# A change to a kernel

A Trainium2 kernel in Tile. Each change is traced through the code before it is run; then its result is given, and at the end why.

## The inputs

From the reference program:

~~~python
D_MODEL = 1024
BATCH = 1
SEQ = 512
DEPTH = 2
D_MIX = 1024
M_HEADS = 4
M_HEAD_DIM = 96
M_WIDTH = M_HEADS * M_HEAD_DIM
M_CHUNK = 128
CONV_WIDTH = 4
A_HEADS = 6
A_NOPE = 64
A_ROPE = 32
A_QK_DIM = A_NOPE + A_ROPE
A_V_DIM = 64
A_WIDTH = A_HEADS * A_V_DIM
A_Q_RANK = 256
A_KV_RANK = 128
ROPE_THETA = 10000.0
Q_BLOCK = 128
C_GROUPS = 4
C_GROUP_DIM = 64
C_WIDTH = C_GROUPS * C_GROUP_DIM
C_CHUNK = 128
IN_SIZES = (M_WIDTH, M_WIDTH, M_WIDTH, M_WIDTH, M_HEADS, M_HEADS,
            A_Q_RANK, A_KV_RANK, A_ROPE, C_WIDTH, C_WIDTH)
D_IN = 4 * M_WIDTH + 2 * M_HEADS + A_Q_RANK + A_KV_RANK + A_ROPE + 2 * C_WIDTH
N_GROUPS = 4
EXPERTS_PER_GROUP = 8
N_EXPERTS = N_GROUPS * EXPERTS_PER_GROUP
TOP_K = 2
D_EXPERT = 256
MOE_BLOCK = 256
EPS = 1e-6
D_MIX_2 = D_MODEL
DN_HEADS = 4
DN_DK = 128
DN_DV = 128
DN_CONV = 4
DN_CHUNK = 64
DN_WIDTH = DN_HEADS * DN_DV
DN_KEY_WIDTH = DN_HEADS * DN_DK
GLA_HEADS = 4
GLA_DK = 64
GLA_DV = 128
GLA_GATE_RANK = 16
GLA_TAU = 16.0
def setup_inputs(seed=0):
    out = dict(first_inputs(seed))
    for name, value in second_inputs(seed + 1).items():
        if name != "x":
            out[name + "_2"] = value
    return out
def setup_inputs(seed=0):
    import zlib
    import numpy as np
    out = dict(_drawn_inputs(seed))
    spreads = {}
    factors = {'m_conv_b': 3.524,
     'a_q_norm': 3.674,
     'a_q_head_norm': 4.794,
     'a_k_head_norm': 3.794,
     'c_v_norm': 7.804,
     'mix_out_norm': 2.816,
     'b_group': 8.0,
     'b_expert': 4.661,
     'gla_gate_b_2': 5.212,
     'dn_norm_g_2': 8.0,
     'gla_norm_g_2': 8.0}
    for name, (base, spread) in spreads.items():
        noise = np.random.default_rng([zlib.crc32(name.encode()), seed]).standard_normal(out[name].shape)
        drawn = base * np.exp(spread * noise) if base else spread * noise
        out[name] = jnp.asarray(drawn.astype(out[name].dtype))
    for name, factor in factors.items():
        out[name] = (out[name] * factor).astype(out[name].dtype)
    return out
~~~

## The kernel

This version passes the check below. Parts that the changes do not touch are left out, as marked.

~~~python
import itertools
import math
from contextlib import ExitStack
import concourse.bass as bass
import concourse.tile as tile
from concourse import mybir
from concourse._compat import with_exitstack
F32 = mybir.dt.float32
F32R = mybir.dt.float32r
BF16 = mybir.dt.bfloat16
I32 = mybir.dt.int32
U8 = mybir.dt.uint8
U32 = mybir.dt.uint32
AF = mybir.ActivationFunctionType
OP = mybir.AluOpType
# ... lines 16 to 18 left out
D = 1024
S = 512
NT = 4
KT = 8
NEG = -1e30
EPS = 1e-6
MH, MD = 4, 96
MW = MH * MD
AH, AQK, AN, AR, AV = 6, 96, 64, 32, 64
AW = AH * AV
CG, CD = 4, 64
NE, DE = 32, 256
# ... lines 31 to 67 left out
class Kernel:
    def __init__(self, ctx, tc, a, out, dbg=None):
# ... lines 70 to 74 left out
        self.cp = ctx.enter_context(tc.tile_pool(name="const", bufs=1))
        self.ps = ctx.enter_context(tc.tile_pool(name="ps", bufs=1, space=PSUM))
        self.dp = ctx.enter_context(tc.tile_pool(name="dp", bufs=1, space=DRAM))
        self.hp = ctx.enter_context(tc.tile_pool(name="hT", bufs=1))
    def acc(self, p=128, n=512, shape=None, dtype=F32):
        return self.ps.tile(shape or [p, n], dtype, tag="acc", name="acc", bufs=3)
    def mx(self, shape, dtype=F32):
        return self.ps.tile(shape, dtype, tag="mx", name="mx", bufs=5)
# ... lines 83 to 86 left out
    def constants_first(self):
        nc, cp = self.nc, self.cp
        self.cos = cp.tile([128, NT, 16], F32, name="cos")
        self.sin = cp.tile([128, NT, 16], F32, name="sin")
        self.ident = cp.tile([128, 128], F32, name="ident")
        self.half = cp.tile([128, 1], F32, name="half")
        self.again = cp.tile([128, 2, KT], F32, name="again")
        with self.tc.tile_pool(name="rope", bufs=1) as tp:
# ... lines 95 to 99 left out
            nc.vector.tensor_scalar(self.ident, ip, 0.0, None, op0=OP.is_equal)
            p = self.mx([128, 16])
            nc.tensor.transpose(p, rows, self.ident[0:16, 0:16])
            nc.vector.tensor_copy(self.again.rearrange("p l k -> p (l k)"), p)
        nc.vector.memset(self.half, -0.5)
    def constants(self):
        nc, cp = self.nc, self.cp
        V = nc.vector
        self.ident_bf = cp.tile([128, 128], BF16, name="ident_bf")
        self.upper = cp.tile([128, 128], F32, name="upper")
        self.supper_bf = cp.tile([128, 128], BF16, name="supper_bf")
        self.ones_bf = cp.tile([128, 128], BF16, name="ones_bf")
        self.ones = cp.tile([128, 128], F32, name="ones")
        self.mask_row = cp.tile([128, 128], BF16, name="mask_row")
        self.mask_col = cp.tile([128, 128], BF16, name="mask_col")
        self.iota = cp.tile([128, 256], F32, name="iota")
        self.tokv = cp.tile([128, NT, 1], F32, name="tokv")
        self.pcol = cp.tile([128, 1], F32, name="pcol")
        self.keyc = cp.tile([128, NE], F32, name="keyc")
        self.tab = cp.tile([NE, 2, NE], F32, name="tab")
        self.lvl = cp.tile([128, 6, 32], U8, name="lvl")
        self.par = cp.tile([128, 2], F32, name="par")
        self.par8 = cp.tile([128, 2], U8, name="par8")
        with self.tc.tile_pool(name="ctmp", bufs=1) as tp:
# ... lines 124 to 128 left out
            V.tensor_copy(self.ident_bf, self.ident)
# ... lines 130 to 164 left out
    def rsqrt(self, pool, src, n, scale, eps, tag):
        nc = self.nc
        if n <= 8:
            t = pool.tile([128, n], F32, name=tag + "_m", tag=tag + "_m")
            nc.vector.tensor_scalar(t, src, scale, eps, op0=OP.mult, op1=OP.add)
            y = pool.tile([128, n], F32, name=tag + "_r", tag=tag + "_r")
            nc.gpsimd.tensor_tensor(y, t, bc(self.half, [128, n]), op=OP.pow)
            return y
        v = pool.tile([128, n], F32, name=tag + "_m", tag=tag + "_m")
        nc.vector.tensor_scalar(v, src, scale, eps, op0=OP.mult, op1=OP.add)
        return self.newton(pool, v, n, tag)
# ... lines 176 to 187 left out
    def transpose_split(self, rows, gain, ks=range(KT)):
        nc = self.nc
        hi, lo = self.split_tiles()
        for k in ks:
            p = self.mx([128, S])
            for t in range(NT):
                nc.tensor.transpose(p[:, t * 128:(t + 1) * 128], rows(t, k), self.ident)
# ... lines 195 to 197 left out
    def split_tiles(self):
        return [self.hp.tile([128, KT, S], F32R, name="hT" + n, tag="hT" + n, bufs=1) for n in ("_hi", "_lo")]
    def transpose_tile(self, hT, t, rows, diag=None):
        nc = self.nc
        hi, lo = hT
        sl = slice(t * 128, (t + 1) * 128)
        for k in range(0, KT, 4):
            p = self.mx([128, 4, 128])
            for j in range(4):
                r = rows[:, (k + j) * 128:(k + j + 1) * 128]
                if diag is None:
                    nc.tensor.transpose(p[:, j], r, self.ident)
                else:
                    nc.tensor.matmul(p[:, j], r, diag, start=True, stop=True)
            nc.scalar.activation(hi[:, k:k + 4, sl], p, AF.Copy)
            nc.vector.tensor_tensor(lo[:, k:k + 4, sl], p, hi[:, k:k + 4, sl].bitcast(F32), op=OP.subtract)
    def stage(self, srcs):
# ... lines 215 to 217 left out
        for k in range(0, KT, m):
            w = self.hp.tile([128, m, n], F32, name="st", tag="st", bufs=2)
# ... lines 220 to 226 left out
    def load_w(self, srcs, gain=None):
        nc = self.nc
        ws, self.staged = self.staged or self.stage(srcs), None
        m, n = ws[0].shape[1:]
        self.turn = 2 - self.turn
        hi, lo = (self.hp.tile([128, KT, n], F32R, name="w" + nm, tag="w%d" % (self.turn + i), bufs=1)
                  for i, nm in enumerate(("_hi", "_lo")))
        for i, w in enumerate(ws):
            sl = slice(m * i, m * i + m)
            if gain is None:
                nc.scalar.activation(hi[:, sl], w, AF.Copy)
                nc.vector.tensor_tensor(lo[:, sl], w, hi[:, sl].bitcast(F32), op=OP.subtract)
                continue
            for j in range(m):
                k = m * i + j
                nc.scalar.activation(hi[:, k], w[:, j], AF.Copy, scale=gain[:, k:k + 1])
                nc.vector.scalar_tensor_tensor(lo[:, k], w[:, j], gain[:, k:k + 1], hi[:, k].bitcast(F32),
                                               op0=OP.mult, op1=OP.subtract)
        return hi, lo
    def mm3(self, out, lhs, rhs, ks=range(KT)):
        lh, ll = lhs
        rh, rl = rhs
        for k in ks:
            self.nc.tensor.matmul(out, lh(k), rh(k), start=(k == ks[0]), stop=False)
            self.nc.tensor.matmul(out, lh(k), rl(k), start=False, stop=False)
            self.nc.tensor.matmul(out, ll(k), rh(k), start=False, stop=(k == ks[-1]))
    def proj_tok(self, hT, w, t, p, c0=0, c1=None, ks=range(KT)):
        hi, lo = hT
        wh, wl = w
        sl = slice(t * 128, (t + 1) * 128)
        c1 = c1 if c1 is not None else wh.shape[2]
        self.mm3(p, (lambda k: hi[:, k, sl], lambda k: lo[:, k, sl]),
                 (lambda k: wh[:, k, c0:c1], lambda k: wl[:, k, c0:c1]), ks)
    def proj_feat(self, hT, w, c0, m, p):
        hi, lo = hT
        wh, wl = w
        self.mm3(p, (lambda k: wh[:, k, c0:c0 + m], lambda k: wl[:, k, c0:c0 + m]),
                 (lambda k: hi[:, k], lambda k: lo[:, k]))
    def conv_silu(self, pool, p, m, w, b, out):
        nc = self.nc
        acc = pool.tile([m, S], F32, name="cv_acc", tag="cv_acc", bufs=2)
        if b is None:
            nc.scalar.activation(acc, p, AF.Copy, scale=w(3))
        else:
            nc.scalar.activation(acc, p, AF.Identity, scale=w(3), bias=b)
        for j in range(1, 4):
            nc.vector.scalar_tensor_tensor(acc[:, j:], p[:, :S - j], w(3 - j), acc[:, j:], op0=OP.mult, op1=OP.add)
        th = pool.tile([m, S], F32, name="cv_th", tag="cv_th", bufs=1)
        nc.scalar.activation(th, acc, AF.Tanh)
        out = acc if out is None else out
        nc.vector.scalar_tensor_tensor(out, th, 1.0, acc, op0=OP.add, op1=OP.mult)
        return out
    def spill(self, x):
        xd = self.dp.tile([S, D], F32, name="xd", tag="xd", bufs=2)
        for t in range(NT):
            self.nc.scalar.dma_start(out=xd[t * 128:(t + 1) * 128], in_=x[:, t])
        return xd
    def open_x(self, name):
        xp = ExitStack()
        pool = xp.enter_context(self.tc.tile_pool(name=name, bufs=1, side="right"))
        return xp, pool.tile([128, NT, D], F32, name="x")
    def load_x(self, x, src, ts=range(NT)):
        for t in ts:
            self.nc.sync.dma_start(out=x[:, t], in_=src[t * 128:(t + 1) * 128])
    def params(self, tp):
        nc, a, cp = self.nc, self.a, self.cp
        names = (("mix_out_norm", KT), ("a_q_norm", 2), ("a_kv_norm", 1), ("ffn_norm", KT), ("gla_gate_b_2", 2),
                 ("dn_norm_g_2", 1), ("gla_norm_g_2", 1))
        n = 2 * sum(k for _, k in names)
        rows = tp.tile([n, 128], F32, name="prows")
        cols = cp.tile([128, n], F32, name="pcols")
        self.col, i = {}, 0
        for nm, k in names:
            nc.sync.dma_start(out=rows[i:i + 2 * k], in_=a[nm].rearrange("l (k p) -> (l k) p", p=128))
            self.col[nm] = cols[:, i:i + 2 * k].rearrange("p (l k) -> p l k", l=2)
            i += 2 * k
        mrows = tp.tile([14, 6 * 128], F32, name="mrows")
        heads = ("a_q_head_norm", "a_k_head_norm")
        for src, r in ((a["m_conv_w"].rearrange("l j c -> (l j) c"), 0), (a["m_conv_b"], 8)):
            nc.sync.dma_start(out=mrows[r:r + src.shape[0]], in_=src)
        for i, nm in enumerate(heads):
            nc.sync.dma_start(out=mrows[10 + 2 * i:12 + 2 * i, 0:AQK], in_=a[nm])
        self.gb = cp.tile([128, 2, 8], F32, name="gb")
        g = a["m_gate_bias"]
        nc.gpsimd.dma_start(out=self.gb, in_=bass.AP(tensor=g.tensor, offset=g.offset, ap=[[0, 128], [1, 16]]))
        p = self.mx([128, n])
        nc.tensor.transpose(p, rows, self.ident[0:n, 0:n])
        nc.vector.tensor_copy(cols, p)
        p = self.mx([128, 6, 14])
        for i in range(6):
            m = 14 if i == 0 else 10
            nc.tensor.transpose(p[:, i, 0:m], mrows[0:m, i * 128:(i + 1) * 128], self.ident[0:m, 0:m])
        self.cw = cp.tile([128, 6, 10], F32, name="cw")
        nc.vector.tensor_scalar(self.cw, p[:, :, 0:10], 0.5, None, op0=OP.mult)
        self.hgc = cp.tile([AQK, 2, 2], F32, name="hgc")
        nc.vector.memset(self.hgc, 1.0)
        nc.vector.tensor_copy(self.hgc[0:AN].rearrange("p i l -> p (i l)"), p[0:AN, 0, 10:14])
        nc.vector.tensor_scalar(self.hgc[:, 0], self.hgc[:, 0], AQK ** -0.5, None, op0=OP.mult)
    def stage_mix(self, l):
        return self.stage([self.a["w_in"][l][:, 1536:1792]])
    def stage_hybrid(self, l):
        w_in = self.a["w_in_2"][l]
        return self.stage([w_in[:, 3592:3608], w_in[:, 2048:2056]])
    def mix_layer(self, l, x, xp, xd):
        nc, a, tc = self.nc, self.a, self.tc
# ... lines 332 to 349 stand in the diff
                with tc.tile_pool(name="prm", bufs=1) as tp:
                    self.params(tp)
                self.constants()
            if xd is None:
                xd = self.spill(x)
            xp.close()
            yst = ExitStack()
            yp = yst.enter_context(tc.tile_pool(name=f"y{l}", bufs=1))
            y = yp.tile([128, NT, D], F32, name="y")
            with ExitStack() as s2:
                lp = s2.enter_context(tc.tile_pool(name=f"ml{l}", bufs=1))
                with ExitStack() as s3:
                    sp = s3.enter_context(tc.tile_pool(name=f"mla{l}", bufs=1))
                    cx = s3.enter_context(tc.tile_pool(name=f"cv{l}", bufs=1))
                    gt = lp.tile([128, NT, 8], F32, name="gt")
                    A = self.mla_in(l, mp, sp, hT, w_in, gt, w0)
                    self.mla_heads(l, sp, A)
                    self.mla_attention(l, sp, A, y)
                    M = self.mlstm_qk(l, mp, lp, cx, hT, w_in)
                with ExitStack() as s3:
                    cp = s3.enter_context(tc.tile_pool(name=f"mlc{l}", bufs=1))
                    sp = s3.enter_context(tc.tile_pool(name=f"sg{l}", bufs=1))
                    M["gt"] = gt
# ... lines 373 to 385 stand in the diff
            rp = wst.enter_context(tc.tile_pool(name="rt%d" % l, bufs=1, side="right"))
            R = self.router_load(l, rp)
            wp = wst.enter_context(tc.tile_pool(name="wp%d" % l, bufs=1, side="right"))
            rq = st.enter_context(tc.tile_pool(name=f"rq{l}", bufs=1))
            for c, t, w in self.out_order(a["w_out"][l]):
                if c == 3:
                    self.router_tile(rq, rp, R, x, t, 0)
                p = self.acc(n=256)
                self.proj_tok(yT, w, t, p, ks=ks)
                xs = x[:, t, c * 256:(c + 1) * 256]
                nc.vector.tensor_tensor(xs, p, xs, op=OP.add)
                if c == 3:
                    self.router_tile(rq, rp, R, x, t, 1)
                    self.split_rows(R, yT, x, t)
            W = {p: self.expert_weights(l, p, wp) for p in range(min(NST, NW - 1))}
            if "xa%d" % l in self.dbg:
                nc.sync.dma_start(out=self.dbg["xa%d" % l].rearrange("(t p) d -> p t d", p=128), in_=x)
        return x, xp, wst, (wp, W, R, yT)
    def out_order(self, w_out):
        w = {}
        for c, t in [(c, t) for c in (0, 1) for t in range(NT)] + [(2, 0), (2, 1), (3, 0), (3, 1),
                                                                  (2, 2), (3, 2), (2, 3), (3, 3)]:
            if c not in w:
                w[c] = self.load_w([w_out[:, c * 256:(c + 1) * 256]])
            yield c, t, w[c]
    def head_norm(self, pool, src, y, heads, dh, tag, pre=None, gate=None, half=None):
        nc = self.nc
        sq = pool.tile([128, heads, dh], F32, name="hn_sq", tag="hn_sq", bufs=1)
        ss = pool.tile([128, heads], F32, name="hn_ss", tag="hn_ss", bufs=2)
        for h in range(heads):
            nc.scalar.activation(sq[:, h], src[:, h], AF.Square, accum_out=ss[:, h:h + 1])
        if pre is not None:
            nc.vector.tensor_tensor(ss, ss, pre, op=OP.mult)
            nc.vector.tensor_tensor(ss, ss, pre, op=OP.mult)
        f = self.rsqrt(pool, ss, heads, 1.0 / dh, EPS, "hn%d" % heads)
        if pre is not None:
            nc.vector.scalar_tensor_tensor(f, f, 1.0 if half is None else half, pre, op0=OP.mult, op1=OP.mult)
        elif half is not None:
            nc.vector.tensor_scalar(f, f, half, None, op0=OP.mult)
        if gate is None:
            nc.vector.tensor_tensor(y, src, bc(f[:, :, None], [128, heads, dh]), op=OP.mult)
        else:
            for h in range(heads):
                nc.vector.scalar_tensor_tensor(y[:, h], src[:, h], f[:, h:h + 1], gate[:, h], op0=OP.mult, op1=OP.mult)
    def gating(self, l, mp, sp, hT, w_in, y):
        nc, a = self.nc, self.a
        ws = sp.tile([128, CG, 128], F32, name="ws")
        nc.gpsimd.dma_start(out=ws, in_=a["c_w_s"][l].rearrange("g t s -> t g s"))
        bs = sp.tile([128, CG], F32, name="bs")
        nc.gpsimd.dma_start(out=bs, in_=a["c_b_s"][l].rearrange("g t -> t g"), allow_slow_non_contiguous=True)
        vg = self.row_bcast(sp, a["c_v_norm"][l], 256, "vg")
        wsT = sp.tile([128, CG, 128], F32, name="wsT")
        p = self.mx([128, CG, 128])
        for g in range(CG):
            nc.tensor.transpose(p[:, g], ws[:, g], self.ident)
        nc.vector.tensor_tensor(wsT, p, bc(self.upper[:, None, :], [128, CG, 128]), op=OP.mult)
        uv = [sp.tile([128, NT, 256], F32, name="gu"), sp.tile([128, NT, 256], F32, name="gv")]
        u, v = uv
        ss = sp.tile([128, NT * CG], F32, name="sg_ss")
        for i in (1, 0):
            w = self.load_w([w_in[:, 1960 + 256 * i:2216 + 256 * i]], self.again[:, l])
            for t in range(NT):
                p = self.acc(n=256)
                self.proj_tok(hT, w, t, p)
                self.gelu(sp, p, uv[i][:, t], 256)
                if i:
                    sq = sp.tile([128, CD], F32, name="sg_sq", tag="sg_sq", bufs=1)
                    for g in range(CG):
                        nc.scalar.activation(sq, v[:, t, g * CD:(g + 1) * CD], AF.Square,
                                             accum_out=ss[:, t * CG + g:t * CG + g + 1])
            if i:
                yield
        r = self.rsqrt(sp, ss, NT * CG, 1.0 / CD, EPS, "sgr")
        for t in range(NT):
            vt = v[:, t].rearrange("p (g d) -> p g d", g=CG)
            nc.vector.tensor_tensor(vt, vt, bc(r[:, t * CG:(t + 1) * CG, None], [128, CG, CD]), op=OP.mult)
            nc.vector.tensor_tensor(v[:, t], v[:, t], vg, op=OP.mult)
        h = sp.tile([128, NT, 256], F32, name="sg_h")
        for g in range(CG):
            p = self.mx([128, NT, CD])
# ... lines 466 to 471 left out
    def gelu(self, pool, p, out, n):
# ... lines 473 to 476 left out
        nc.scalar.activation(t, p, AF.Square)
# ... lines 478 to 529 left out
    def mla_in(self, l, mp, sp, hT, w_in, gt, w0):
# ... lines 531 to 538 left out
        ss = sp.tile([128, 2, NT], F32, name="mla_ss")
        gb = self.gb[:, l]
        for c0, n in ((1536, 256), (1792, 168)):
            w = w0 if c0 == 1536 else self.load_w([w_in[:, c0:c0 + n]], self.again[:, l])
# ... lines 543 to 549 left out
        for t in range(NT):
            for i, (c0, n) in enumerate(((0, 256), (256, 128))):
                sq = sp.tile([128, 256], F32, name="mla_sq", tag="mla_sq", bufs=1)
                nc.scalar.activation(sq[:, :n], raw[:, t, c0:c0 + n], AF.Square, accum_out=ss[:, i, t:t + 1])
        rq = self.rsqrt(sp, ss[:, 0], NT, 1.0 / 256, EPS, "mlaq")
        rk = self.rsqrt(sp, ss[:, 1], NT, 1.0 / 128, EPS, "mlak")
        cT = sp.tile([128, 3, S], F32, name="cT")
        for b in range(3):
            p = self.mx([128, S])
            for t in range(NT):
                nc.tensor.transpose(p[:, t * 128:(t + 1) * 128], raw[:, t, b * 128:(b + 1) * 128], self.ident)
# ... lines 561 to 577 left out
    def mla_heads(self, l, sp, A):
# ... lines 579 to 581 left out
        ks = sp.tile([128, NT], F32, name="ks")
        for t in range(NT):
            sq = sp.tile([128, AH, AQK], F32, name="mla_s2", tag="mla_s2", bufs=2)
            nc.scalar.activation(sq, q[:, t], AF.Square)
            nc.vector.tensor_reduce(hs[:, 0, t], sq, axis=AX.X, op=OP.add)
            sq = sp.tile([128, AH, AQK], F32, name="mla_s2", tag="mla_s2", bufs=2)
            nc.scalar.activation(sq[:, :, :AN], kv[:, t, :, :AN], AF.Square)
            nc.vector.tensor_reduce(hs[:, 1, t], sq[:, :, :AN], axis=AX.X, op=OP.add)
            sq = sp.tile([128, AR], F32, name="mla_s3", tag="mla_s3", bufs=2)
            nc.scalar.activation(sq, raw[:, t, 384:416], AF.Square, accum_out=ks[:, t:t + 1])
        nc.vector.tensor_tensor(hs[:, 1], hs[:, 1], bc(ks[:, :, None], [128, NT, AH]), op=OP.add)
        hr = self.rsqrt(sp, hs.rearrange("p a t h -> p (a t h)"), 2 * NT * AH, 1.0 / AQK, EPS, "mlah")
# ... lines 594 to 606 left out
    def mla_attention(self, l, sp, A, y):
# ... lines 608 to 610 left out
        def head(h):
            d = H[h] = dict(T=[])
            for i, (src, g) in enumerate(((q, self.hgc[:, 0, l:l + 1]), (kv, self.hgc[:, 1, l:l + 1]))):
                p = self.mx([AQK, S])
                for t in range(NT):
                    nc.tensor.transpose(p[:, t * 128:(t + 1) * 128], src[:, t, h, 0:AQK], self.ident)
# ... lines 617 to 621 left out
        def probs(h, t):
# ... lines 623 to 630 left out
            nc.scalar.activation(e[:, :n], p, AF.Exp, bias=d["nm"][:, t:t + 1], accum_out=d["rs"][:, t:t + 1])
            d["e", t] = e
        def turn(h, t):
# ... lines 634 to 636 left out
            for j in range(t + 1):
                nc.tensor.transpose(pt[:, j * 128:(j + 1) * 128], e[:, j * 128:(j + 1) * 128], self.ident)
# ... lines 639 to 663 left out
    def mlstm_qk(self, l, mp, lp, cx, hT, w_in):
# ... lines 665 to 668 left out
        for i in range(3):
            w = self.load_w([w_in[:, 256 * i:256 * i + 256]], self.again[:, l])
# ... lines 671 to 683 left out
    def mlstm_v(self, l, mp, lp, hT, w_in, Mx):
# ... lines 685 to 690 left out
        for c0, parts in ((1280, ()), (768, ((0, 192, 0, 0), (192, 64, 2, 0))), (1024, ((0, 32, 2, 64), (32, 96, 3, 0)))):
            if c0 == 768:
                yield
            w = self.load_w([w_in[:, c0:c0 + 256]], self.again[:, l])
# ... lines 695 to 705 left out
    def mlstm_scan(self, sp, Mx, y):
# ... lines 707 to 723 left out
        for t in range(NT):
            sl = slice(t * 128, (t + 1) * 128)
            nc.tensor.matmul(pu[:, sl], ic[:, t], self.ident, start=True, stop=False)
# ... lines 727 to 737 left out
        R = sp.tile([4, 2, S], F32, name="R")
# ... lines 739 to 745 left out
        id4 = self.ident[0:4, 0:4]
# ... lines 747 to 772 left out
        for c in range(NT):
# ... lines 774 to 785 left out
            if c < NT - 1:
                pk = self.mx([128, MH, MD])
                for h in range(MH):
                    nc.tensor.transpose(pk[:, h], qk[1][h][:, sl], self.ident[0:MD, 0:MD])
# ... lines 790 to 830 left out
    def router_load(self, l, rp):
        nc, a = self.nc, self.a
        R = {}
# ... lines 834 to 855 left out
    def router_tile(self, mp, rp, R, x, t, part):
        nc = self.nc
        V = nc.vector
        ks = range(6) if part == 0 else range(6, KT)
        c0, c1 = 128 * ks[0], 128 * (ks[-1] + 1)
        if part == 0:
            R["xt"] = mp.tile([128, KT, 128], F32, name="rxt", tag="rxt", bufs=2)
            R["ss"] = rp.tile([128, 2], F32, name="rss", tag="rss", bufs=2)
            R["p"] = self.mx([128, 40])
        xt, ss, pl = R["xt"], R["ss"], R["p"]
        for i in range(0, len(ks), 4):
            kk = ks[i:i + 4]
            p = self.mx([128, len(kk), 128])
            for j, k in enumerate(kk):
                nc.tensor.transpose(p[:, j], x[:, t, k * 128:(k + 1) * 128], self.ident)
            if i or part:
# ... lines 872 to 874 left out
        sq = mp.tile([128, 768], F32, name="rsq", tag="rsq", bufs=1)
        nc.scalar.activation(sq[:, 0:c1 - c0], x[:, t, c0:c1], AF.Square, accum_out=ss[:, part:part + 1])
        for k in ks:
            nc.tensor.matmul(pl, xt[:, k], R["wr"][:, k], start=(k == 0), stop=(k == KT - 1))
        if part == 0:
            V.tensor_scalar(ss[:, 0:1], ss[:, 0:1], 1.0 / D, EPS, op0=OP.mult, op1=OP.add)
            return
        r = R["rs"][:, t:t + 1]
        V.scalar_tensor_tensor(ss[:, 1:2], ss[:, 1:2], 1.0 / D, ss[:, 0:1], op0=OP.mult, op1=OP.add)
        nc.gpsimd.tensor_tensor(r, ss[:, 1:2], self.half, op=OP.pow)
# ... lines 885 to 895 left out
        le = lb[:, 8:40].rearrange("p (g e) -> p g e", g=4)
        V.tensor_tensor(le, le, bc(pen[:, :, None], [128, 4, 8]), op=OP.add)
# ... lines 898 to 908 left out
    def split_rows(self, R, hT, x, t):
# ... lines 910 to 913 left out
        xr = self.hp.tile([128, KT, 128], F32, name="xr", tag="st", bufs=2)
        for k in range(0, KT, 4):
            ks = slice(k, k + 4)
            nc.scalar.activation(hi[:, ks], xv[:, ks], AF.Copy, scale=r)
            nc.scalar.activation(xr[:, ks], xv[:, ks], AF.Copy, scale=r)
            nc.gpsimd.tensor_tensor(lo[:, ks], xr[:, ks], hi[:, ks].bitcast(F32), op=OP.subtract)
    def expert_weights(self, l, e, pool=None):
        nc, a = self.nc, self.a
        ws = []
        for i, (nm, k, n) in enumerate((("w1", KT, DE), ("w3", KT, DE), ("w2", 2, D))):
            if pool is None:
                w = self.hp.tile([128, k, n], F32, name=nm, tag="w%d" % i, bufs=1)
# ... lines 926 to 933 left out
    def moe_layer(self, l, x, wp, W, R, hT, nxt=None):
        nc, a, tc = self.nc, self.a, self.tc
        V = nc.vector
        with ExitStack() as st:
            mp = st.enter_context(tc.tile_pool(name=f"moe{l}", bufs=1))
# ... lines 939 to 948 left out
                oh = mp.tile([128, NT, n], F32R, name="oh", tag="oh", bufs=1)
                for t in range(NT):
                    o2 = mp.tile([128, n], F32, name="oh2", tag="oh2", bufs=1)
# ... lines 952 to 954 left out
            def gather(oh, n, tag="st"):
                m = 4 if tag == "st" else KT
                for k in range(KT):
                    if k % m == 0:
                        xt = self.hp.tile([128, m, n], F32, name="xt", tag=tag, bufs=2 if tag == "st" else 1)
# ... lines 960 to 971 left out
            id32 = self.ident[0:NE, 0:NE]
# ... lines 973 to 977 left out
            V.scalar_tensor_tensor(scr, key, 1.0, id32, op0=OP.mult, op1=OP.mult, accum_out=own[:, 0:1])
            V.tensor_scalar(scr, key, own[:, 0:1], 0.0, op0=OP.is_gt, op1=OP.add, accum_out=own[:, 1:2])
# ... lines 980 to 995 left out
            slot = mp.tile([128, 2, NT], F32, name="slot")
# ... lines 997 to 999 left out
            for i in range(2):
                sc = mp.tile([128, NT, NE], F32, name="sc", tag="sc", bufs=1)
                V.tensor_tensor(sc, v, E[:, i], op=OP.mult)
                V.reduce_sum(slot[:, i], sc, axis=AX.X)
            V.scalar_tensor_tensor(scr, cnt, 1.0, id32, op0=OP.mult, op1=OP.mult, accum_out=own[:, 2:3])
# ... lines 1005 to 1042 left out
                g = mp.tile([m, 2, 128], F32, name="gg", tag="gg", bufs=1)
# ... lines 1044 to 1046 left out
            def turned(g, m):
                pT = self.mx([128, 2, m])
                for k in range(2):
                    nc.tensor.transpose(pT[:, k], g[:, k], self.ident[0:m, 0:m])
# ... lines 1051 to 1053 left out
            def down(gT, segs, m, f, ws):
# ... lines 1055 to 1057 left out
                yb = self.hp.tile([m, 2, D], F32R, name="yb", tag="w3", bufs=1)
# ... lines 1059 to 1070 left out
                    for h in range(2):
                        sl = slice(512 * h, 512 * h + 512)
                        p = self.acc()
                        for i in range(2):
                            nc.tensor.matmul(p, to[:, t * 128:(t + 1) * 128], yb[:, i, sl], start=(i == 0), stop=(i == 1))
                        V.tensor_tensor(x[:, t, sl], p, x[:, t, sl], op=OP.add)
                        yield
            def loads(segs):
                for c, m, p in segs:
                    if p not in W:
                        load(p, nc.sync.value_load(order[0:1, p:p + 1], min_val=0, max_val=NE - 1))
            def more():
                many = nc.values_load(order[0:1, NE:NE + 1], min_val=0, max_val=NE)
                with tc.If(many > 0):
                    code = mp.tile([128, 2, NT], F32, name="code")
                    V.scalar_tensor_tensor(v, bc(self.iota[:, None, 0:NE], [128, NT, NE]), float(S), rank, op0=OP.mult, op1=OP.add)
                    V.scalar_tensor_tensor(v, v, 1.0, ov, op0=OP.add, op1=OP.mult)
                    for i in range(2):
                        sc = mp.tile([128, NT, NE], F32, name="sc", tag="sc", bufs=1)
                        V.tensor_tensor(sc, v, E[:, i], op=OP.mult)
                        V.reduce_sum(code[:, i], sc, axis=AX.X)
                    V.tensor_scalar(code, code, -1.0, None, op0=OP.add)
                    base = mp.tile([128, 1], F32, name="base")
                    V.memset(base, 0.0)
                    V.tensor_copy(tv[:, :, 1], code[:, 1])
                    with tc.For_i(0, NE, 1) as e:
                        w = self.expert_weights(l, e, wp)
                        with tc.For_i(0, S // WIN, 1):
                            oh = one_hot(code, base, WIN)
                            xo = list(gather(oh, WIN, "w3"))
                            sg = [(0, WIN, w)]
                            gT = turned(up(xo, 0, sg, WIN), WIN)
                            run(down(gT, sg, WIN, *table(oh, base, 0, WIN)))
                            V.tensor_scalar(base, base, float(WIN), None, op0=OP.add)
                    V.tensor_copy(tv[:, :, 1], slot[:, 1])
            fill, late, n = None, None, len(GROUPS)
            i = n % 2
            for g0, g1 in [(0, i)] * i + [(j, j + 2) for j in range(i, n, 2)]:
                loads(GROUPS[g0])
                if g0 == CHECK:
                    run(down(turned(late[0], 128), *late[1:]))
                    late = None
                    more()
                if g0:
                    oh = one_hot(slot, 128.0 * g0, 128 * (g1 - g0))
                xt, steps = [], gather(oh, 128 * (g1 - g0))
                if late:
                    run(steps, 3, xt)
                    gT = turned(late[0], 128)
                    run(steps, 2, xt)
                    fill = down(gT, *late[1:])
                run(steps, KT, xt)
                for g in range(g0, g1):
                    loads(GROUPS[g])
                    tab = table(oh, 128.0 * g, 128 * (g - g0), 128)
                    segs = [(c, m, W[p]) for c, m, p in GROUPS[g]]
                    late = up(xt, 128 * (g - g0), segs, 128, itertools.islice(fill or (), 5 if g < g1 - 1 else 8)), segs, 128, *tab
                    if g < g1 - 1:
                        run(fill, 2)
                        gT = turned(late[0], 128)
                        run(fill)
                        fill = down(gT, *late[1:])
            if nxt:
                self.staged = nxt()
            run(down(turned(late[0], 128), *late[1:]))
            if "xm%d" % l in self.dbg:
                nc.sync.dma_start(out=self.dbg["xm%d" % l].rearrange("(t p) d -> p t d", p=128), in_=x)
    def gate_weights(self, mp, lg, pen, E, pw):
        nc = self.nc
        V = nc.vector
        sh4, sh32 = [128, NT, 4], [128, NT, NE]
        gm = mp.tile([128, NT], F32, name="gm")
        self.tc.keep_in_program_order(V.reduce_max(gm, lg[:, :, 0:4], axis=AX.X))
        ge = mp.tile(sh4, F32, name="ge")
        V.tensor_tensor(ge, lg[:, :, 0:4], bc(gm[:, :, None], sh4), op=OP.subtract)
        nc.scalar.activation(ge, ge, AF.Exp)
        gs = mp.tile([128, NT], F32, name="gs")
        V.reduce_sum(gs, ge, axis=AX.X)
        V.reciprocal(gs, gs)
        V.scalar_tensor_tensor(ge, pen, 0.0, ge, op0=OP.is_equal, op1=OP.mult)
# ... lines 1151 to 1157 stand in the diff
        em = mp.tile([128, NT], F32, name="em")
        V.reduce_max(em, le, axis=AX.X)
        V.tensor_tensor(le, le, bc(em[:, :, None], sh32), op=OP.subtract)
        nc.scalar.activation(le, le, AF.Exp)
        for i in range(2):
            t32 = mp.tile(sh32, F32, name="t32", tag="sc", bufs=1)
            V.tensor_tensor(t32, le, E[:, i], op=OP.mult)
            V.reduce_sum(pw[:, i], t32, axis=AX.X)
        pd = mp.tile([128, NT], F32, name="pd")
        V.tensor_tensor(pd, pw[:, 0], pw[:, 1], op=OP.add)
        V.reciprocal(pd, pd)
        V.tensor_tensor(pd, pd, gate, op=OP.mult)
        V.tensor_tensor(pw, pw, bc(pd[:, None, :], [128, 2, NT]), op=OP.mult)
    def hybrid_layer(self, l, x, xp, xd):
        nc, a, tc = self.nc, self.a, self.tc
        V = nc.vector
        with ExitStack() as st:
            mp = st.enter_context(tc.tile_pool(name=f"hyb{l}", bufs=1))
            hT = self.split_tiles()
            for t in range(NT):
                self.transpose_tile(hT, t, x[:, t])
            if xd is None:
                xd = self.spill(x)
            xp.close()
            yg = mp.tile([128, NT, 512], F32, name="yg")
            w_in = a["w_in_2"][l]
            gn = [self.col[nm][:, l] for nm in ("dn_norm_g_2", "gla_norm_g_2")]
            w = self.load_w([w_in[:, 3592:3608], w_in[:, 2048:2056]])
            p = self.acc(p=24)
            self.proj_feat(hT, w, 0, 24, p)
            sm = mp.tile([24, S], F32, name="sm")
            nc.scalar.activation(sm, p, AF.Copy)
            with ExitStack() as s2:
                dp = s2.enter_context(tc.tile_pool(name=f"dn{l}", bufs=1))
                gp = s2.enter_context(tc.tile_pool(name=f"gla{l}", bufs=1))
                with ExitStack() as s3:
                    lp = s3.enter_context(tc.tile_pool(name=f"gll{l}", bufs=1))
                    G = self.gla_in(l, mp, gp, lp, hT, w_in, sm)
                    cx = s3.enter_context(tc.tile_pool(name=f"cv2{l}", bufs=1))
                    N = self.delta_in(l, mp, dp, cx, hT, w_in, sm)
                    self.gla_levels(lp, gp, G)
                with tc.tile_pool(name=f"dni{l}", bufs=1) as ip:
                    self.delta_prep(ip, dp, N)
                    self.delta_inverse(ip, dp, N)
                self.gla_out(l, mp, gp, G, hT, w_in, yg)
                with tc.tile_pool(name=f"dns{l}", bufs=1) as sp:
                    yd = mp.tile([128, NT, 512], F32, name="yd")
                    self.delta_scan(sp, N, yd)
                    self.gla_scan(sp, G, yg)
                    self.delta_out(l, mp, sp, gp, N, hT, w_in, yd)
            ys = (yd, yg)
            if "yb%d" % l in self.dbg:
                for i in range(2):
                    nc.sync.dma_start(out=self.dbg["yb%d" % l].rearrange("(t p) d -> p t d", p=128)[:, :, i * 512:i * 512 + 512],
                                      in_=ys[i])
            xp, x = self.open_x(f"xb{l}")
            self.load_x(x, xd)
            yT = self.transpose_split(lambda t, k: ys[k // 4][:, t, (k % 4) * 128:(k % 4 + 1) * 128],
                                      lambda k: gn[k // 4])
            with tc.tile_pool(name=f"ln{l}", bufs=1) as lp:
                lg = self.row_bcast(lp, a["ln_g_2"][l], D, "lng")
                lb = self.row_bcast(lp, a["ln_b_2"][l], D, "lnb")
                for c, t, w in self.out_order(a["w_out_2"][l]):
                    p = self.acc(n=256)
                    self.proj_tok(yT, w, t, p)
                    xs = x[:, t, c * 256:(c + 1) * 256]
                    V.scalar_tensor_tensor(xs, xs, ALPHA, p, op0=OP.mult, op1=OP.add)
                    if c < 3:
                        continue
                    mv = lp.tile([128, 2], F32, name="mv", tag="mv", bufs=2)
                    stt = lp.tile([128, 2, 6], F32, name="bst", tag="bst", bufs=2)
                    for i in range(2):
                        V.bn_stats(stt[:, i], x[:, t, i * 512:(i + 1) * 512])
                    V.bn_aggr(mv, stt)
                    r = self.rsqrt(lp, mv[:, 1:2], 1, 1.0, EPS, "ln%d" % (t % 2))
                    V.tensor_scalar(x[:, t], x[:, t], mv[:, 0:1], r, op0=OP.subtract, op1=OP.mult)
                    V.tensor_tensor(x[:, t], x[:, t], lg, op=OP.mult)
                    V.tensor_tensor(x[:, t], x[:, t], lb, op=OP.add)
                    if l == 1:
                        self.written = True
# ... lines 1238 to 1244 left out
    def gla_in(self, l, mp, op, sp, hT, w_in, sm):
        nc, a = self.nc, self.a
        V = nc.vector
        w2 = sp.tile([16, 256], F32, name="gw2")
# ... lines 1249 to 1267 left out
        for i, dst in ((1, kT), (0, qT)):
            w = self.load_w([w_in[:, 2056 + 256 * i:2312 + 256 * i]])
# ... lines 1270 to 1286 left out
        for c in range(NT - 1):
            p = self.mx([128, 2, 128])
            for m in range(2):
                nc.tensor.transpose(p[:, m], kd[:, m, c * 128:(c + 1) * 128], self.ident)
# ... lines 1291 to 1297 left out
        at = op.tile([128, NT, 4, 128], F32, name="gat")
# ... lines 1299 to 1346 left out
    def gla_out(self, l, mp, sp, G, hT, w_in, yg):
# ... lines 1348 to 1350 left out
        for c0 in (0, 256):
            w = self.load_w([w_in[:, 2568 + c0:2824 + c0]])
# ... lines 1353 to 1356 left out
        for c0 in (0, 256):
            w = self.load_w([w_in[:, 3080 + c0:3336 + c0]])
# ... lines 1359 to 1363 left out
    def gla_scan(self, sp, G, yg):
        nc = self.nc
        V = nc.vector
        qe, kt, eB, at, gv = G["qe"], G["kt"], G["eB"], G["at"], G["gv"]
# ... lines 1368 to 1382 left out
        for c in range(NT):
# ... lines 1384 to 1391 left out
            for h in range(2):
                self.head_norm(sp, po[h], yg[:, c].rearrange("p (m r d) -> p m r d", r=2, m=2)[:, :, h], 2, 128, "gla",
                               gate=yg[:, c].rearrange("p (m r d) -> p m r d", r=2, m=2)[:, :, h], half=0.5)
    def delta_in(self, l, mp, dp, cx, hT, w_in, sm):
# ... lines 1396 to 1401 left out
        nc.tensor.transpose(p.rearrange("p j h -> p (j h)"), rows, self.ident[0:48, 0:48])
# ... lines 1403 to 1407 left out
        for t in range(NT):
            nc.tensor.transpose(p[:, t], sm[:, t * 128:(t + 1) * 128], self.ident[0:24, 0:24])
# ... lines 1410 to 1425 left out
        g = dp.tile(sh, F32, name="dg")
# ... lines 1427 to 1443 left out
        ss = dp.tile([128, 2, 4, NT], F32, name="dss")
        rk = dp.tile([128, 4, NT], F32, name="drk")
        for i in (2, 3, 0, 1, 4, 5):
            w = self.load_w([w_in[:, 256 * i:256 * i + 256]])
            for m in range(2):
# ... lines 1449 to 1458 left out
                for t in range(NT):
                    nc.tensor.transpose(p[:, t], o[:, t * 128:(t + 1) * 128], self.ident)
# ... lines 1461 to 1463 left out
                sq = cx.tile([128, 128], F32, name="dsq", tag="dsq", bufs=1)
                for t in range(NT):
                    nc.scalar.activation(sq, p[:, t], AF.Square, accum_out=ss[:, i // 2, h, t:t + 1])
                if i >= 2:
                    r = self.rsqrt(cx, ss[:, 1, h], NT, 1.0, EPS, "drk")
                    V.tensor_tensor(kt[:, :, h], p, bc(r[:, :, None], [128, NT, 128]), op=OP.mult)
                    p = self.mx([128, NT, 128])
                    for t in range(NT):
                        nc.tensor.transpose(p[:, t], kt[:, t, h], self.ident)
                    nc.scalar.activation(kT[:, h], p.rearrange("p t d -> p (t d)"), AF.Copy)
        rq = self.rsqrt(dp, ss[:, 0].rearrange("p h t -> p t h"), 16, 128.0, 128.0 * EPS, "drq")
# ... lines 1475 to 1664 left out
    def delta_out(self, l, mp, sp, zp, N_, hT, w_in, yd):
        z = sp.tile([128, NT, 512], F32, name="dz")
        for c0 in (0, 256):
            w = self.load_w([w_in[:, 1536 + c0:1792 + c0]])
# ... lines 1669 to 1672 left out
        for c in range(NT):
            yv, zv = (a[:, c].rearrange("p (h d) -> p h d", h=4) for a in (yd, z))
            self.head_norm(sp, yv, yv, 4, 128, "dn", pre=N_["rq"][:, 4 * c:4 * c + 4], gate=zv, half=0.5)
# ... lines 1676 to 1705 left out
_INS = ['x', 'positions', 'attn_norm', 'w_in', 'm_conv_w', 'm_conv_b', 'm_gate_bias', 'a_q_norm', 'a_kv_norm', 'a_w_uq',
# ... lines 1707 to 1731 left out
~~~

## The check

Each version is built for the chip and then run in the instruction-level simulator with its race detector on. The run must end, and the outputs must be finite and agree with the reference within bounds. A version can fail by a data race, a semaphore race, a deadlock, NaN or inf, wrong values, a read of memory that it has not written, or a refusal by the build. The simulator fills memory that was never written with NaN and refuses most reads of bytes that still belong to an earlier tile. Tile gives a tile its slot at its first write; tiles of one tag take their slots in the order in which the code first writes them, while other ready work may be reordered; a deadlock over slots is found when the kernel is built. The race detector takes semaphore waits and drains, with what follows from them, as order. Queue order serves between TensorE's matmuls and transposes, except in the row-tile case below; on another engine it does not order a compute instruction's write after an earlier compute instruction's read, whatever the distance. It also counts as data races, when nothing orders them, two engines on one PSUM bank and 32-partition quadrant, reads included; two matmuls from different row tiles of one tiling mode into one bank and quadrant; and two Pool instructions in which different Q7 cores both read or both write the same 16 partitions, the cores being counted from each operand's start partition. A wait on an engine's compute instruction covers its earlier compute instructions. Most reads of SBUF or PSUM bytes last written under another tensor's name are refused, padding included.

## Change 1, to the kernel above

~~~diff
--- before.py
+++ after.py
@@ -332,18 +332,21 @@
         with ExitStack() as st:
             mp = st.enter_context(tc.tile_pool(name=f"mix{l}", bufs=1))
             w_in = a["w_in"][l]
-            if l:
-                w0 = self.load_w([w_in[:, 1536:1792]], self.again[:, l])
             hT = self.split_tiles()
-            with tc.tile_pool(name=f"hn{l}", bufs=1) as hp:
-                for t in range(NT):
-                    sq = hp.tile([128, D], F32, name="hn", tag="hn", bufs=1)
-                    ss = hp.tile([128, 1], F32, name="nr_ss", tag="nr_ss", bufs=2)
-                    nc.scalar.activation(sq, x[:, t], AF.Square, accum_out=ss)
-                    r = self.rsqrt(hp, ss, 1, 1.0 / D, EPS, "nr%d" % (t % 2))
-                    dg = hp.tile([128, 128], F32, name="dg", tag="dg", bufs=2)
-                    nc.vector.tensor_scalar(dg, self.ident, r, None, op0=OP.mult)
-                    self.transpose_tile(hT, t, x[:, t], dg)
+            for t in range(NT):
+                ss = self.cp.tile([128, 2], F32, name="nss", tag="nss", bufs=2)
+                for i in range(2):
+                    sq = self.mx([128, 512])
+                    nc.scalar.activation(sq, x[:, t, 512 * i:512 * i + 512], AF.Square, accum_out=ss[:, i:i + 1])
+                nc.vector.tensor_scalar(ss[:, 0:1], ss[:, 0:1], 1.0 / D, EPS, op0=OP.mult, op1=OP.add)
+                nc.vector.scalar_tensor_tensor(ss[:, 1:2], ss[:, 1:2], 1.0 / D, ss[:, 0:1], op0=OP.mult, op1=OP.add)
+                r = self.cp.tile([128, 1], F32, name="nr", tag="nr", bufs=2)
+                nc.gpsimd.tensor_tensor(r, ss[:, 1:2], self.half, op=OP.pow)
+                dg = self.cp.tile([128, 128], F32, name="dg", tag="dg", bufs=2)
+                nc.vector.tensor_scalar(dg, self.ident, r, None, op0=OP.mult)
+                self.transpose_tile(hT, t, x[:, t], dg)
+                if t == 1 and l:
+                    w0 = self.load_w([w_in[:, 1536:1792]], self.again[:, l])
             if l == 0:
                 w0 = self.load_w([w_in[:, 1536:1792]], self.again[:, l])
                 self.staged = self.stage([w_in[:, 1792:1960]])
@@ -373,13 +376,13 @@
                     v = self.mlstm_v(l, mp, lp, hT, w_in, M)
                     g = self.gating(l, mp, sp, hT, w_in, y)
                     sc = self.mlstm_scan(cp, M, y)
-                    for part in (v, g, sc, g, v, sc, sc):
+                    for part in (v, g, sc, v, sc, sc, g):
                         next(part, None)
             if "y%d" % l in self.dbg:
                 nc.sync.dma_start(out=self.dbg["y%d" % l].rearrange("(t p) d -> p t d", p=128), in_=y)
             xp, x = self.open_x(f"xa{l}")
             self.load_x(x, xd)
-            ks = (3, 4, 5, 6, 7, 0, 1, 2)
+            ks = (3, 4, 5, 0, 1, 2, 6, 7)
             yT = self.transpose_split(lambda t, k: y[:, t, k * 128:(k + 1) * 128], lambda k: self.col["mix_out_norm"][:, l, k:k + 1], ks=ks)
             yst.close()
             wst = ExitStack()
@@ -1151,7 +1154,7 @@
         gate = mp.tile([128, NT], F32, name="gate")
         V.reduce_sum(gate, ge, axis=AX.X)
         V.tensor_tensor(gate, gate, gs, op=OP.mult)
-        le = mp.tile(sh32, F32, name="gle")
+        le = mp.tile(sh32, F32, name="gle", tag="sc", bufs=1)
         q = V.tensor_tensor(le.rearrange("p t (g e) -> p t g e", g=4), lg[:, :, 8:40].rearrange("p t (g e) -> p t g e", g=4),
                         bc(pen[:, :, :, None], [128, NT, 4, 8]), op=OP.add)
         self.tc.keep_in_program_order(q)
~~~

### Trace

1. The hunks, in order.
   - Hunk 1 (`mix_layer`, norm): the pool `hn{l}` goes. Per `t` there are now `nss`, `nr` and `dg` in the `const` pool (`bufs=2` each), two `mx` PSUM tiles as scratch for the squares, and a Pool `pow`. For `l = 1` the load of `w0` moves from before `split_tiles` to after `t == 1`.
   - Hunk 2: the generator order becomes `(v, g, sc, v, sc, sc, g)`, and `ks` becomes `(3, 4, 5, 0, 1, 2, 6, 7)`.
   - Hunk 3 (`gate_weights`): `le`, named `gle`, gets `tag="sc", bufs=1` in pool `mp`.

2. Hunk 1, values. At `t = 0`, `i = 0` squares `x[:, 0, 0:512]` into `ss[:, 0:1]` and `i = 1` squares `x[:, 0, 512:1024]` into `ss[:, 1:2]`. Column 0 then becomes s0/1024 + EPS, and column 1 becomes s1/1024 + column 0, which is the mean square plus EPS. The power with `self.half` = -0.5 gives the reciprocal root. This is the same arithmetic as `router_tile` uses. `t = 2` and `t = 3` repeat it in the rotated slots. Nothing is added or counted twice.

3. Hunk 1, operands. Is `self.half` written before Pool reads it? `nc.vector.memset(self.half, -0.5)` is in `constants_first`, whose `self.ident` this same loop already needs, so it has to come first; the line that calls it is left out. The Pool instruction has `r`, `ss[:, 1:2]` and `self.half`, all SBUF tiles of `cp`, so the rule that GpSimd cannot access PSUM is kept. `sq` is a PSUM destination of a ScalarE activation with fp32 elements, and the Trainium skill's page on PSUM allows ScalarE writes of 4-byte dtypes. 512 fp32 are 2048 bytes, exactly one bank.

4. Hunk 1, banks. Tags `acc` (3) and `mx` (5) make 8 banks, the full PSUM, and no tag is added. Per `t`, `mx` is taken four times: two `sq` and two `p` in `transpose_tile`. With five slots, the sixth `mx` tile waits for the first, a `sq` whose only accessor is one activation. That activation depends on `x` alone, so it completes and the slot is freed. `p` is freed after the ScalarE copy into `hi` and the VectorE subtraction into `lo`. No tile is held past its own `t`, so there is no cycle here. Two engines on one bank within a tile are ordered by Tile's dependencies.

5. Hunk 1, slots of `dg`, `nss` and `nr`. The third `dg` (`t = 2`) waits for the matmuls of `t = 0`, which wait for nothing later. The growth is about 1 KiB per partition for `dg` plus small padded columns, while the larger `hn` pool is gone. No sum is needed.

6. Hunk 1, `w0`. For `l = 1`, does anything read `w0` before `t == 1` assigns it? Its first use is `self.mla_in(l, mp, sp, hT, w_in, gt, w0)`, after the loop. For `l = 0` the old assignment stays after the loop. `load_w` takes `self.staged` if present, else stages the weights itself. Its tags `st`, `w0` to `w3` differ from `hT_hi` and `hT_lo`, so having the `hT` writes come first makes neither wait on itself.

7. Hunk 2, counts. The old tuple advances `v` twice, `g` twice and `sc` three times, and the new tuple does the same. `v` yields once at `c0 == 768` and finishes at its second turn, which still comes before the second turn of `sc`. `g` yields once under `if i:` after the `gv` half, and its second turn now comes last. It still runs before `transpose_split` reads `y`, and before the `sg{l}` pool closes with `s3`. What `sc` holds across its yields lies in left-out lines. `g` shares `mx` with it, and nothing printed shows a tile kept across them.

8. Hunk 2, `ks`. The new tuple holds 0 to 7 once each. `mm3` uses `start=(k == ks[0])`, hence k = 3 first, and `stop` with `ks[-1]` = 7. k = 3 opens each group with its `start` matmul and the other 23 matmuls accumulate. The gain is indexed by `k`, not by position. Columns 768 to 1023 (k = 6, 7), which by width belong to the gating, are now read last, matching the later turn of `g`. The sum is only reordered.

9. Hunk 3, the tag. Which other tiles of `mp` carry `sc`? In the same function stands `t32 = mp.tile(sh32, F32, name="t32", tag="sc", bufs=1)`, from the same parameter `mp` and of the same shape, 4·32·4 = 512 bytes per partition. So `le` and both `t32` tiles share one slot. What are the lifetimes?
   - `le` is first written by the `tensor_tensor` that adds `pen`. It is read by `V.reduce_max(em, le, ...)`, then updated in place by the subtraction and by `AF.Exp`.
   - In the loop, `i = 0`: `V.tensor_tensor(t32, le, E[:, i], op=OP.mult)` reads `le` and makes the first write to `t32`.
   - `i = 1`: the same line reads `le` again, with a new `t32`.

10. Following the slot by hand. At the first `tensor_tensor` of `i = 0`, `t32` needs the only slot of `sc`, held by `le`. `le` is released after all of its accessors. Two of these are still ahead: this very instruction, as a reader, and the `i = 1` multiply. The instruction therefore waits for a release that waits for the instruction. Could the tiles become an in-place update? They are separate tiles from separate `tile()` calls, and a slot passes on only by release. Could a second slot exist? Each `sc` call printed says `bufs=1`. Could reordering help? Tiles of one tag are first written in code order, and the reader and the writer are one instruction, so no order separates them. Nothing closes this one.

11. Is the function reached on every build? Its call is in left-out lines, but `mp`, `lg`, `pen`, `E` and `pw` are the router's quantities, and it is the printed code that computes the expert weights `pw`. Nothing printed makes it conditional. Should `mp` be some other pool, the self-wait is the same, because both tiles come from that one parameter.

12. Would the bytes rather be overwritten silently? That would need a slot given to `t32` while `le` has pending readers. Tile waits for the release instead, so neither a race nor stale data is met first. The build stops while scheduling, before the simulator starts.

13. Weighing. Hunks 1 and 2 show no fault in the printed lines; the riskiest there is the gating turn moved to the end, with part of `sc` unseen. Hunk 3 makes a wait on itself on every schedule: `t32` needs the slot of `le` in the instruction that reads `le`. The forecast is a deadlock over slots, found when the kernel is built.

Verdict before the run: it deadlocks (chance of passing: 3 in 100).

### Result

The version deadlocked.

~~~text
DeadlockException: Deadlock detected!
Tile oh2_4133 (needed by I-4134, InstTensorScalarPtr from kernel.py::955) is waiting for a slot of tag 'oh2' (without tag= or offset=, a tile's tag is its name) of pool 'moe0' (bufs=1); all of that tag's slots are held by oh2_4130.
Tile oh_4129 (needed by I-4132, InstTensorScalarPtr from kernel.py::956) is waiting for a slot of tag 'oh' (without tag= or offset=, a tile's tag is its name) of pool 'moe0' (bufs=1); all of that tag's slots are held by oh_3704.
Tile t32_3735 (needed by I-3736, InstTensorTensor from kernel.py::1167) is waiting for a slot of tag 'sc' of pool 'moe0' (bufs=1); all of that tag's slots are held by gle_3729.
Tile gg_4080 (needed by I-4081, InstTensorScalarPtr from kernel.py::1047) is waiting for a slot of tag 'gg' (without tag= or offset=, a tile's tag is its name) of pool 'moe0' (bufs=1); all of that tag's slots are held by gg_3924.
Tile w2_4110 (needed by I-4111, InstDMACopy from kernel.py::934) is waiting for a slot of tag 'w2' (without tag= or offset=, a tile's tag is its name) of pool 'wp0' (bufs=4); all of that tag's slots are held by w2_3760, w2_3775, w2_3966, w2_3981.
If the tiles on a line above must be live at the same time, raise bufs= for their tag or give some of them another tag.
  line 1730, in kernel: with _tile.TileContext(nc) as tc:
~~~

## Trying a fix

Steps 9 and 10 found it: `t32_3735`, needed by I-3736 at line 1167, waits for the one `sc` slot of `moe0`, held by `gle_3729`, which I-3736 itself reads. The repair must part `le` from `sc`; sharing `oh2` adds no bytes.

~~~diff
--- before.py
+++ after.py
@@ -1155,5 +1155,5 @@
         V.reduce_sum(gate, ge, axis=AX.X)
         V.tensor_tensor(gate, gate, gs, op=OP.mult)
-        le = mp.tile(sh32, F32, name="gle", tag="sc", bufs=1)
+        le = mp.tile(sh32, F32, name="gle", tag="oh2", bufs=1)
         q = V.tensor_tensor(le.rearrange("p t (g e) -> p t g e", g=4), lg[:, :, 8:40].rearrange("p t (g e) -> p t g e", g=4),
                         bc(pen[:, :, :, None], [128, NT, 4, 8]), op=OP.add)
~~~

`t32` then waits only for earlier `sc` tiles, whose readers do not need it. `le` takes the `oh2` slot between calls of `one_hot`; nothing in `gate_weights` writes another `oh2` tile, so no wait on itself remains. `le` needs 512 bytes, and a 256-column `oh2` has more, so the space stays shared. The risk is a left-out caller or use of `oh2`, or a fault in the unreached second layer. Chance of passing: 88 in 100.

The patched version passed the check.

The run confirms that parting `le` from `sc` removes the wait on itself, and that two slots of `dg` fit beside it; the patched version was not run on a chip. The patch cures the fault and still shares a slot. It gives up some freedom: `le` and the tiles of `one_hot` now wait for each other. That `le` falls between calls of `one_hot` rested on left-out lines. A tag of its own would also break the cycle, if the space allows it. So would a second slot for `sc`, in which `t32` could be written while `le` holds the first, so parting `le` from `sc` is not the only repair.

## Why change 1 failed

Tile's rule on slots decides the case: tiles of one tag share its `bufs` slots, and a slot is released only after every accessor of the tile that holds it. An instruction that reads one tile and first writes another in the same single slot waits for itself. Before the change `le` had no `tag=`, so its tag was its name, `gle`, with a slot apart from that of `t32`.

On a chip. The build stops while the instructions are being ordered, so no program exists and nothing reaches a chip.

The trace in hindsight. The forecast of a deadlock was right, for the right cause: steps 9 and 10 decided it, and they hold. The recount agrees: 4·32·4 = 512 bytes, eight banks from 3 + 5, and two, two and three turns for `v`, `g` and `sc` in both tuples.

Step 5 is unsound where it says that no sum is needed. The pool `hn{l}` was closed after the norm, while `dg`, `nss` and `nr` stay in the `const` pool, which `ctx` holds open, so the pool that went does not pay for them in the later phases. The passing run shows that they fit in the patched version.

Steps 3, 7 and 11 rested partly on left-out lines: the call of `constants_first`, what `sc` holds across its yields, and the call of `gate_weights`. The message on `t32_3735` settles the pool in the last, naming `moe0`. The patched version keeps the norm and turn-order edits as the change wrote them, and passed; no run tested either alone.

To carry over. When a change puts a tile under an existing tag, look for a first write of another tile of the tag that comes while all its slots are held. If that instruction also accesses a tile whose release it needs, or if an access that the release needs must come after it, it waits for itself, and the build finds a deadlock.
